# A change to a kernel

A Trainium2 kernel in raw Bass. Each change is traced through the code before it is run; then its result is given, and at the end why.

## The inputs

From the reference program:

~~~python
D_MODEL = 2048
BATCH = 1
SEQ = 256
DEPTH = 1
DEC_BATCH = 8
DEC_SEQ = 8
PAST_LEN = 2048
PAGE_SIZE = 128
CONV_W = D_MODEL // 4
NSA_W = D_MODEL // 2
MLSTM_W = D_MODEL // 4
MIX_W = CONV_W + NSA_W + MLSTM_W
CONV_K = 3
HEAD_DIM = 64
NSA_HEADS = NSA_W // HEAD_DIM
NSA_KV_HEADS = 4
NSA_GROUP = NSA_HEADS // NSA_KV_HEADS
CMP_STRIDE = 16
CMP_BLOCK = 2 * CMP_STRIDE
SEL_BLOCK = 64
SEL_TOPN = 16
WINDOW = 512
SEL_QBLOCK = 64
WIN_QBLOCK = 128
MLSTM_HEADS = 4
MLSTM_DH = MLSTM_W // MLSTM_HEADS
MLSTM_CHUNK = 64
PEER_HEADS = 8
PEER_NKEYS = 128
PEER_EXPERTS = PEER_NKEYS * PEER_NKEYS
PEER_DKEY = 256
PEER_TOPK = 16
PEER_TBLOCK = 128
RMS_EPS = 1e-6
MASK_BIG = 1e9
SPLIT_SIZES = (CONV_W, CONV_W, CONV_W, NSA_W, 6 * NSA_KV_HEADS * HEAD_DIM, 3 * NSA_HEADS,
               MLSTM_W, MLSTM_W, MLSTM_W, MLSTM_W, MLSTM_HEADS, MLSTM_HEADS)
IN_COLS = sum(SPLIT_SIZES)
kernel_name = 'hymba_conv_nsa_mlstm_peer_step'
~~~

The reference program's inputs, by name, type and shape:

~~~text
x_prompt: float32 [1, 256, 2048]
x_sample: float32 [8, 8, 2048]
cache_nsa_kv: float32 [1, 160, 128, 4, 4, 64]
state_win_kv: float32 [1, 8, 512, 2, 4, 64]
state_conv: float32 [1, 8, 2, 512]
state_mlstm_C: float32 [1, 8, 4, 128, 128]
state_mlstm_n: float32 [1, 8, 4, 128]
state_mlstm_m: float32 [1, 8, 4]
page_table: int32 [8, 16]
norm1_g: float32 [1, 2048]
w_in: float32 [1, 2048, 6200]
conv_w: float32 [1, 3, 512]
mlstm_gate_b: float32 [1, 2, 4]
mlstm_norm_g: float32 [1, 512]
w_out: float32 [1, 2048, 2048]
norm2_g: float32 [1, 2048]
peer_wq: float32 [1, 2048, 2048]
peer_subkeys: float32 [1, 8, 2, 128, 128]
peer_u: float32 [1, 16384, 2048]
peer_v: float32 [1, 16384, 2048]
final_norm_g: float32 [2048]
~~~

## The kernel

This version passes the check below. Parts that the changes do not touch are left out, as marked.

~~~python
from contextlib import ExitStack
import numpy as np
import concourse.bass as bass
from concourse import mybir
F32 = mybir.dt.float32
I32 = mybir.dt.int32
BF16 = mybir.dt.bfloat16
U32 = mybir.dt.uint32
ALU = mybir.AluOpType
ACT = mybir.ActivationFunctionType
AX = mybir.AxisListType.X
P = 128
D = 2048
SEQ, DEC_B, DEC_S = 256, 8, 8
PAST, PAGE = 2048, 128
NPAGE = PAST // PAGE
CONV_W, NSA_W, ML_W = 512, 1024, 512
HD, KVH, GRP = 64, 4, 4
HEADS = KVH * GRP
WIN = 512
MH, DH = 4, 128
PH, NKEY, TOPK = 8, 128, 16
EPS = 1e-6
NEG = -1e30
BIG = 1e9
GELU_C = 2.0 * (2.0 / np.pi) ** 0.5
GELU_K = 0.044715
CB, CC, CH = 0, 512, 1024
ZQ = 1536
ZKV = 2560
ZG = 4096
ZMQ, ZMK, ZMV, ZMO = 4144, 4656, 5168, 5680
ZMI, ZMF = 6192, 6196
ZC = 6200
TILES = 3
ROWS = [128, 128, 64]
KT = D // P
WC = 512
NFULL = ZC // WC
TAIL = ZC - NFULL * WC
NSLOT = 4
KS = KT // NSLOT
W_IN, W_REST = 4 * NFULL, 32
NBUF, NBUF_END = 4, 8
V_MID = [64, 128]
EXPERTS = PH * TOPK
COLS = [EXPERTS, EXPERTS, EXPERTS // 2]
def gather_order():
    order = [("u", 0, c) for c in range(COLS[0])]
    order += [("v", 0, c) for c in range(V_MID[0])]
    order += [("u", 1, c) for c in range(COLS[1])]
    order += [("v", 0, c) for c in range(V_MID[0], V_MID[1])]
    end = len(order)
    order += [("u", 2, c) for c in range(COLS[2])]
    order += [("v", 0, c) for c in range(V_MID[1], COLS[0])]
    order += [("v", t, c) for t in (1, 2) for c in range(COLS[t])]
    assert end % NBUF == 0
    slot = [p % NBUF if p < end else (p - end) % NBUF_END for p in range(len(order))]
    before = [slot[:p].count(b) for p, b in enumerate(slot)]
    freed = [max([q + 1 for q in range(p) if slot[q] == b], default=0) for p, b in enumerate(slot)]
    return order, slot, before, freed
# ... lines 62 to 100 left out
    def __init__(self, eng):
        self.eng, self.n = eng, {}
    def own(self, ins, sem):
        self.n[sem] = self.n.get(sem, 0) + 1
        ins.then_inc(sem, 1)
        self.eng.wait_ge(sem, self.n[sem])
def bc(ap, shape):
    return ap.to_broadcast(shape)
def hybrid_step(nc, at, ncol, const, x_prompt, x_sample, cache_nsa_kv, state_win_kv, state_conv, state_mlstm_C,
# ... lines 110 to 114 left out
    with ExitStack() as ctx:
        def sem(name):
            return ctx.enter_context(nc.semaphore(name))
        CONST = 0
        SMALL = CONST + ncol
        R_BUF = SMALL + 1600
        R_H = R_BUF + NBUF * D
        R_ACC = R_H + 2 * D
        R_PROD = R_ACC + D
        R_X = R_PROD + D // 2
        R_XT = R_X + D
        R_Y = R_XT + D
        R_SKT = R_Y + D
        R_RING = R_SKT + D
        R_Z = R_RING + NSLOT * KS * WC
        R_TEMP = R_Z + 2 * ZC
        ARENA = 53200
        arena = ctx.enter_context(nc.sbuf_tensor("arena", [P, ARENA], F32))
        def mem(start, cols):
            assert start + cols <= ARENA
            return arena[:, start:start + cols]
        def mem3(start, a, b):
            return mem(start, a * b).rearrange("p (a b) -> p a b", a=a)
        KONST = mem(CONST, ncol)
        X, XT, Y = mem(R_X, D), mem3(R_XT, KT, P), mem(R_Y, D)
        QP = mem3(R_Y, 16, P)
        RING = mem(R_RING, NSLOT * KS * WC).rearrange("p (s k n) -> p s k n", s=NSLOT, k=KS)
        TAILW = mem3(R_RING, KT, TAIL)
        Z = [mem(R_Z, ZC), mem(R_Z + ZC, ZC), mem(R_Z, ZC)]
        G2B = [z[:, 0:D] for z in Z]
        XS, XTS = mem(R_Z + ZC, D), mem3(R_Y, KT, 64)
        STAGE = mem3(R_Y + 1024, 2, WC)
        SKT = mem3(R_SKT, 16, P)
        SK = mem3(R_Z + ZC, 16, P)
        BUF = [mem(R_BUF + D * n, D) for n in range(NBUF)] + [mem(R_RING + D * n, D) for n in range(NBUF_END - NBUF)]
        H = [mem(R_H, D), mem(R_H + D, D), mem(R_H, D)]
        ACC = [mem(R_ACC, D), mem(R_Z + ZC, D), X]
        HALF = mem(R_Y, D)
        PROD = mem(R_PROD, D // 2).bitcast(BF16)
        GE1, GE2 = mem(R_PROD, EXPERTS), mem(R_PROD + EXPERTS, EXPERTS)
        PP = mem(R_RING, 2048).rearrange("p (u g n) -> p u g n", u=2, g=4)
        PPT = mem3(R_RING + 2048, 2, 512)
        PCM, PCT = mem(R_RING + 3072, 256), mem(R_RING + 3328, 256)
        VBD = mem3(R_RING + 3584, 2, 512)
        KC = mem3(R_RING + 4608, 2, 16)
        OTMP = mem(R_RING + 4640, 256)
        CREP = mem3(R_RING + 4896, 2, 128)
        CW = [mem3(R_X, 3, 512)] * 2 + [mem3(R_Z + ZC + 3072, 3, 512)]
        QT, KTS, KTW = mem3(R_TEMP, 8, P), mem3(R_TEMP + 1024, 2, SEQ), mem3(R_TEMP + 1536, 2, SEQ)
        MQT = mem3(R_TEMP + 2048, MH, P)
        MKT = mem3(R_TEMP + 2560, MH, SEQ)
        MD, MW, MWT, DG = (mem(R_TEMP + 3584 + 256 * n, 256) for n in range(4))
        KW = mem3(R_TEMP + 4608, 2, DH)
        HN = mem(R_TEMP + 4864, DH)
        CP = mem(R_TEMP + 4992, DH)
        N32 = mem(R_TEMP + 5120, DH)
        ZERO2 = mem(R_TEMP + 5248, 512)
        PAGES = [mem(R_Z + ZC + 1024 * g, 1024) for g in range(6)] + [mem(R_RING + 1024 * g, 1024) for g in range(8)] \
            + [mem(R_XT + 1024 * g, 1024) for g in range(2)]
        WINP = [Z[2][:, ZQ + 512 * w:ZQ + 512 * w + 512] for w in range(2)] + [mem(R_X + 512 * w, 512) for w in range(2)]
        QTS = mem3(R_X + 1024, 8, 64)
        KTN = mem(R_X + 1536, 256).rearrange("p (b i n) -> p b i n", b=2, i=2)
        OROW = mem3(R_X + 1792, 3, 64)
        SS, SW, PC = mem(R_TEMP, 2056), mem(R_TEMP + 2056, 520), mem(R_TEMP + 2576, 128)
        KTG, PTB = mem3(R_TEMP + 2704, 2, 512), mem3(R_TEMP + 3728, 2, 512)
        CK, CV = mem3(R_TEMP + 4752, 2, 128), mem(R_TEMP + 5008, 256)
        QB, VN = mem3(R_TEMP + 5264, 2, 128), mem3(R_TEMP + 5520, 2, 256)
        assert R_TEMP + 6032 <= ARENA
        OS = [mem(R_XT, 1024), mem(R_XT + 1024, 1024), mem(R_Z + ZC + 4608, 1024)]
        MC, VB, QCM = (mem3(R_Z + ZC + 1024 * n, DEC_B, DH) for n in range(3))
        SC, SCW = mem3(R_RING, 16, P), mem3(R_RING + D, 16, P)
        CAND, CANDW = mem3(R_RING + 2 * D, PH, 256), mem3(R_RING + 3 * D, PH, 256)
        OH = mem(R_XT, D)
        TV, TIF = mem3(R_Y, 16, TOPK), mem3(R_Y + 256, 16, TOPK)
        TI = mem3(R_Y + 512, 16, TOPK).bitcast(U32)
        CVAL, FHI, FLO, E1, E2 = (mem3(R_Y + 768 + 128 * n, PH, TOPK) for n in range(5))
        CPOS, CHI, CLO = (mem3(R_Y + 1408 + 128 * n, PH, TOPK).bitcast(U32) for n in range(3))
        GSUM = mem(R_Y + 1792, PH)
        GFB = mem(R_Z + ZC + 2 * D, D)
        XSQ = mem(R_TEMP + 3584, D)
        JUNK = [XSQ, mem(R_Z + ZC + D, D)]
        def k_(name):
            a, b = at[name]
            return KONST[:, a:b]
        small_at = [SMALL]
        def small(cols):
            a = small_at[0]
            small_at[0] += cols
            assert small_at[0] <= R_BUF, small_at[0] - SMALL
            return arena[:, a:a + cols]
        def small3(a, b):
            return small(a * b).rearrange("p (a b) -> p a b", a=a)
        G1T, G2T, GB = small(KT), small(KT), small(8)
        ss, rstd = small(4), small(4)
        WAITED = small(1)
        GATE = small(48)
        PT_ROW = small(128).bitcast(I32)
# ... lines 212 to 217 left out
        DECD, DECB = small3(MH, DEC_B), small3(MH, DEC_B)
        NT, NO = small(32), small(36)
        EIDX, GG = small3(TILES, EXPERTS).bitcast(I32), small3(TILES, EXPERTS)
        DOTS = small(EXPERTS)
        ps = ctx.enter_context(nc.psum_tensor("ps", [P, 8, 512], F32))
        ld_const, ld_x, ld_small, ld_pt = sem("ld_const"), sem("x_in"), sem("ld_small"), sem("ld_page_table")
        v_own, a_own, a_xn = sem("vector_step_done"), sem("x_ss_or_root"), sem("x_scaled")
        v_rstd1, t_x, v_xt = sem("rstd1_ready"), sem("x_transposed"), sem("xt_stored")
# ... lines 226 to 228 left out
        ld_xs, a_zs, st_z, ld_z = sem("sample_x_in"), sem("sample_z_staged"), [sem("sample_z_stored%d" % n) for n in range(2)], sem("sample_z_in")
# ... lines 230 to 255 left out
        ld_g2, ld_gf, ld_sk, t_sk, v_sk, a_qp, t_sc, a_sc = (
            sem("norm2_g_in"), sem("final_g_in"), sem("subkeys_in"), sem("subkeys_transposed"), sem("subkeys_t_stored"),
            sem("peer_q_stored"), sem("key_scores_done"), sem("key_scores_stored"))
        v_cd, a_cd, v_route, v_acc0 = sem("candidates_shifted"), sem("gates_exp"), sem("routes_ready"), sem("peer_sum_starts")
# ... lines 260 to 264 left out
        SCALE = HD ** -0.5
        YB = CONV_W
        YM = CONV_W + NSA_W
        UNITS = [(br, kv) for br in (1, 2) for kv in range(KVH)]
        NU = len(UNITS)
        UT0 = [0, NU]
        rows = lambda t: slice(0, ROWS[t])
        W0, W1 = [0, W_IN + W_REST], [W_IN, 2 * W_IN + W_REST, 2 * W_IN + 2 * W_REST]
        ORDER, SLOT, BEFORE, FREED = gather_order()
        def w_part(w, c, part):
            return w[0].rearrange("(k p) n -> p k n", p=P)[:, KS * part:KS * part + KS, bass.ts(c, WC)]
# ... lines 276 to 281 left out
                def selected_keys(g):
                    for hp in range(2):
                        for q in range(4):
                            last = nc.tensor.transpose(ps[:, (2, 4)[g % 2] + hp, q * 128:q * 128 + 128],
                                                       PAGES[4 * g + q][:, 512 + hp * 128:640 + hp * 128], ident)
                    last.then_inc(t_kt, 1)
# ... lines 288 to 389 left out
            def unit_scores(n):
                br, kv = UNITS[n]
                hp, e = kv // 2, kv % 2
                w = (t + 1) * P
                keys = (KTS, KTW)[br - 1]
                if n >= 2:
                    pe.wait_ge(v_um, NU * t + n - 1)
                for g in range(GRP):
                    out = ps[:, 2 * (n % 2) + g // 2, (g % 2) * 256:(g % 2) * 256 + w]
                    last = nc.tensor.matmul(out, QT[64 * e:64 * e + 64, hp * 4 + g, :], keys[64 * e:64 * e + 64, hp, 0:w], start=True, stop=True)
                last.then_inc(t_us, 1)
# ... lines 401 to 468 left out
                    def pages(b, part, done):
                        for g in range(NPAGE):
                            page = sp.value_load(PT_ROW[0:1, bass.ds(b * NPAGE + g, 1)], min_val=0, max_val=cache_nsa_kv.shape[1] - 1)
                            sp.dma_start(PAGES[g][:, part], cache_nsa_kv[0].rearrange("g p a h d -> g p (a h d)")[bass.ds(page, 1)]
                                         .rearrange("g p n -> (g p) n")[:, part]).then_inc(done, 16)
                    def window(b):
                        for w in range(4):
                            sp.dma_start(WINP[w], state_win_kv[0].rearrange("b (w p) a h d -> b w p (a h d)", p=P)[bass.ds(b, 1), w]
                                         .rearrange("b p n -> (b p) n")).then_inc(win_in, 16)
                    def values(b):
                        sp.wait_ge(t_pv, b * 7 + 7)
                        for n in range(2):
                            sp.dma_start(VN[0:8, n, :], new_kv.rearrange("(b s) n -> b s n", s=8)[bass.ds(b, 1), :, 768 + 512 * n:1024 + 512 * n]
                                         .rearrange("b s n -> (b s) n")).then_inc(vnew_in, 16)
                        pages(b, slice(768, 1024), pv_in)
                    def branches(b):
                        sp.wait_ge(v_or, b + 2)
                        for n in range(3):
                            sp.dma_start(branch_out[n].rearrange("b q h d -> b h q d")[bass.ds(b, 1)].rearrange("b h q d -> (b h) q d"),
                                         OROW[:, n, :]).then_inc(st_or, 16)
# ... lines 489 to 577 left out
        def _(pe):
            ident, ones, comp = k_("ident"), k_("ones"), k_("compress")
            pe.wait_ge(ld_const, 16)
            def transposed(t, src, done, bank=0):
                r = ROWS[t]
                for j in range(4):
                    for q in range(4):
                        k = 4 * j + q
                        last = nc.tensor.transpose(ps[:, bank + j, q * P:q * P + r], src[0:r, k * P:(k + 1) * P], ident[0:r, 0:r])
                    last.then_inc(done, 1)
            for t in range(TILES):
# ... lines 589 to 629 left out
                def mlstm_qk():
                    for n, o in ((0, ZMQ), (1, ZMK)):
                        for h in range(MH):
                            last = nc.tensor.transpose(ps[:, 3 + 2 * n, h * P:h * P + r], z[0:r, o + h * P:o + h * P + P], ident[0:r, 0:r])
                        last.then_inc(t_mt, 1)
# ... lines 635 to 731 left out
                for c in range(4):
                    if c >= 2:
                        pe.wait_ge(a_qp, 16 * t + 4 * c - 4)
                    for s in range(NSLOT):
# ... lines 736 to 738 left out
                        for j in range(4):
                            for k in range(KS):
                                last = nc.tensor.matmul(ps[:, 4 * ((c + 1) % 2) + j, 0:r], RING[:, s, k, j * P:j * P + P], XT[:, KS * s + k, 0:r],
                                                        start=(s == 0 and k == 0), stop=(s == 3 and k == KS - 1))
                        last.then_inc(w_used, 1)
                pe.wait_ge(a_qp, 16 * t + 16)
                for j in range(4):
                    for q in range(4):
                        last = nc.tensor.matmul(ps[0:r, j, q * P:q * P + P], QP[:, 4 * j + q, 0:r], SKT[:, 4 * j + q], start=True, stop=True)
                    last.then_inc(t_sc, 1)
        @block.scalar
        def _(act):
            act.sem_inc(a_z, 4)
            act.sem_inc(a_zs, 4)
            def gelu_exp(t):
                act.wait_ge(v_ge, t + 1)
                nc.scalar.activation(GE1[:, 0:COLS[t]], GE1[:, 0:COLS[t]], ACT.Exp, scale=-GELU_C).then_inc(a_ge, 1)
            for t in range(TILES):
                m, r, z = ROWS[t], rows(t), Z[t]
                for u, x in ([(0, X)], [(1, X), (2, XS)], [])[t]:
                    act.wait_ge(ld_x, 16 * u + 16) if u < 2 else act.wait_ge(ld_xs, 16)
                    nc.scalar.activation(XSQ[rows(u)], x[rows(u)], ACT.Square, accum_out=ss[rows(u), 0:1]).then_inc(a_own, 1)
                    act.wait_ge(v_rstd1, 2 * u + 1)
                    nc.scalar.activation(rstd[rows(u), 0:1], ss[rows(u), 0:1], ACT.Sqrt).then_inc(a_own, 1)
                    act.wait_ge(v_rstd1, 2 * u + 2)
                    nc.scalar.activation(x[rows(u)], x[rows(u)], ACT.Copy, scale=rstd[rows(u), 0:1]).then_inc(a_xn, 1)
                    act.wait_ge(a_xn, u + 1)
                if t < 2:
                    for c in range(NFULL + 1):
                        o, w = c * WC, WC if c < NFULL else TAIL
                        act.wait_ge(w_used, W0[t] + 4 * c + 4) if c < NFULL else act.wait_ge(z_done, t + 1)
                        nc.scalar.copy(z[r, o:o + w], ps[r, 4 + c % 4, 0:w]).then_inc(a_z, 1)
                        if t:
                            if c >= 2:
                                act.wait_ge(st_z[c % 2], 16 * (c // 2))
                            nc.scalar.copy(STAGE[rows(2), c % 2, 0:w], ps[rows(2), c % 4, 0:w]).then_inc(a_zs, 1)
                            act.wait_ge(a_zs, c + 5)
                            act.dma_start(z_rows[:, o:o + w], STAGE[rows(2), c % 2, 0:w]).then_inc(st_z[c % 2], 16)
                    act.wait_ge(a_z, 13 * t + 17)
                    if t:
                        gelu_exp(0)
                else:
                    act.wait_ge(ld_z, 16)
                nc.scalar.activation(GATE[r], z[r, ZG:ZG + 48], ACT.Exp, scale=-1.0).then_inc(a_gate, 1)
                nc.scalar.activation(z[r, ZMO:ZMO + 512], z[r, ZMO:ZMO + 512], ACT.Exp, scale=-1.0).then_inc(a_sig, 1)
                def mlstm_qk():
                    for bank, out in ((3, MQT[:, :, 0:m]), (5, MKT[:, :, P * (t % 2):P * (t % 2) + m])):
                        act.wait_ge(t_mt, 2 * t + 1 + bank // 5)
                        nc.scalar.copy(out, ps[:, bank].rearrange("p (h n) -> p h n", h=MH)[:, :, 0:m]).then_inc(a_mt, 1)
                if t < 2:
                    mlstm_qk()
                    act.wait_ge(v_pcm, t + 1)
                    nc.scalar.activation(PCM, PCM, ACT.Exp, scale=SCALE).then_inc(a_pce, 1)
                    def unit_exp(n):
                        act.wait_ge(v_um, NU * t + n + 1)
                        for g in range(GRP):
                            row = PP[:, n % 2, g, 0:(t + 1) * P]
                            nc.scalar.activation(row, row, ACT.Exp, bias=pmx[:, n % 2, g:g + 1], scale=SCALE,
                                                 accum_out=psm[:, n % 2, g:g + 1]).then_inc(a_ue, 1)
# ... lines 798 to 808 left out
                            def at_batch(per, more):
                                return bb * (2 * per) + (x * per + more)
# ... lines 811 to 813 left out
                            def keys(g):
                                act.wait_ge(t_kt, at_batch(5, g + 1))
                                if g == 2:
                                    act.wait_ge(t_wins, at_batch(1, 1))
                                elif g > 2:
                                    act.wait_ge(t_sel, at_batch(4, g - 2))
                                bank = (4, 2)[g % 2]
                                nc.scalar.copy((KTG, PTB)[g % 2], ps[:, bank:bank + 2, :]).then_inc(a_kt, 1)
                            def probs(n):
                                act.wait_ge(t_pt, at_batch(7, n + 1))
                                act.wait_ge(t_pv, at_batch(7, n + 6))
                                if n == 0:
                                    nc.scalar.copy(PTB[:, 0, 0:128], ps[:, 4, 0:128]).then_inc(a_pt, 1)
                                elif n == 2:
                                    nc.scalar.copy(PTB[0:8, 0, 0:256], ps[0:8, 4, 0:256]).then_inc(a_pt, 1)
                                else:
                                    nc.scalar.copy(PTB[:, n % 2, :], ps[:, 4 + n % 2, :]).then_inc(a_pt, 1)
# ... lines 831 to 853 left out
                for h in range(MH):
# ... lines 855 to 857 left out
                    act.wait_ge(t_mwt, MH * t + h + 1)
                    nc.scalar.copy(MWT[r, 0:w], ps[r, 2, 0:w]).then_inc(a_mwt, 1)
                if t == 1:
                    act.wait_ge(v_wl, 1)
# ... lines 862 to 866 left out
                act.wait_ge(v_ssq, t + 1)
                nc.scalar.activation(SSQ[r, t], SSQ[r, t], ACT.Sqrt).then_inc(a_ssq, 1)
                for j in range(4):
                    act.wait_ge(t_y, 4 * t + j + 1)
                    nc.scalar.copy(XT[:, 4 * j:4 * j + 4, 0:m], ps[:, j].rearrange("p (q n) -> p q n", q=4)[:, :, 0:m]).then_inc(a_yt, 1)
                act.wait_ge(v_x1, 4 * t + 4)
                nc.scalar.activation(Y[r], X[r], ACT.Square, accum_out=ss[r, 1:2]).then_inc(a_ss2, 1)
                act.wait_ge(v_ss2, 2 * t + 1)
                nc.scalar.activation(rstd[r, 1:2], ss[r, 1:2], ACT.Sqrt).then_inc(a_ss2, 1)
                act.wait_ge(v_ss2, 2 * t + 2)
                nc.scalar.activation(H[t][r], X[r], ACT.Copy, scale=rstd[r, 1:2]).then_inc(a_h, 1)
                for k in range(KT):
                    if k % 4 == 0:
                        act.wait_ge(t_h, 4 * t + k // 4 + 1)
                    nc.scalar.activation(XT[:, k, 0:m], ps[:, k // 4, (k % 4) * P:(k % 4) * P + m], ACT.Copy, scale=G2T[:, k:k + 1]).then_inc(a_ht, 1)
                for c in range(4):
                    act.wait_ge(w_used, W1[t] + 16 + 4 * c + 4)
                    for j in range(4):
                        nc.scalar.copy(QP[:, 4 * c + j, 0:m], ps[:, 4 * ((c + 1) % 2) + j, 0:m]).then_inc(a_qp, 1)
                for j in range(4):
                    act.wait_ge(t_sc, 4 * t + j + 1)
                    nc.scalar.copy(SC[r, 4 * j:4 * j + 4], ps[r, j].rearrange("p (q n) -> p q n", q=4)).then_inc(a_sc, 1)
                act.wait_ge(v_cd, t + 1)
                nc.scalar.activation(GG[r, t], GG[r, t], ACT.Exp).then_inc(a_cd, 1)
            gelu_exp(2)
            for t in range(TILES):
                r = rows(t)
                act.wait_ge(v_x2, t + 1)
                nc.scalar.activation(JUNK[t % 2][r], ACC[t][r], ACT.Square, accum_out=ss[r, t:t + 1]).then_inc(a_ss3, 1)
                act.wait_ge(v_ss3, t + 1)
                nc.scalar.activation(rstd[r, t:t + 1], ss[r, t:t + 1], ACT.Sqrt).then_inc(a_ss3, 1)
        @block.vector
        def _(dve):
            cnt = Counts(dve)
            taken = [0]
            def own(ins, plain=False):
                cnt.own(ins, v_own)
                if plain:
                    nc.vector.memset(WAITED, 0.0)
            def take(n):
                for p in range(taken[0], taken[0] + n):
                    kind, t, c = ORDER[p]
                    rows_in = BUF[SLOT[p]]
                    dve.wait_ge(g_in[SLOT[p]], 16 * BEFORE[p] + 16)
                    if kind == "u":
                        nc.vector.tensor_tensor_reduce(out=PROD, in0=rows_in, in1=H[t], scale=1.0, scalar=0.0, op0=ALU.mult,
                                                       op1=ALU.add, accum_out=DOTS[:, c:c + 1]).then_inc(g_used, 1)
                    else:
                        nc.vector.scalar_tensor_tensor(out=ACC[t], in0=rows_in, scalar=GG[:, t, c:c + 1], in1=ACC[t],
                                                       op0=ALU.mult, op1=ALU.add).then_inc(g_used, 1)
                    dve.wait_ge(g_used, p + 1)
                taken[0] += n
# ... lines 919 to 936 left out
            def gates(t):
                n = slice(0, COLS[t])
                own(nc.vector.tensor_tensor(GE1[:, n], DOTS[:, n], DOTS[:, n], ALU.mult))
                own(nc.vector.tensor_scalar(GE1[:, n], GE1[:, n], GELU_K, 1.0, ALU.mult, ALU.add))
                nc.vector.tensor_tensor(GE1[:, n], GE1[:, n], DOTS[:, n], ALU.mult).then_inc(v_ge, 1)
                dve.wait_ge(a_ge, t + 1)
                own(nc.vector.tensor_scalar(GE2[:, n], GE1[:, n], 1.0, None, ALU.add))
                own(nc.vector.reciprocal(GE2[:, n], GE2[:, n]))
                own(nc.vector.tensor_tensor(GE2[:, n], GE2[:, n], DOTS[:, n], ALU.mult))
                own(nc.vector.tensor_tensor(GG[:, t, n], GE2[:, n], GG[:, t, n], ALU.mult))
            def first_mean(t):
                dve.wait_ge(a_own, 2 * t + 1)
                nc.vector.tensor_scalar(ss[rows(t), 0:1], ss[rows(t), 0:1], 1.0 / D, EPS, ALU.mult, ALU.add).then_inc(v_rstd1, 1)
            def first_rstd(t):
                dve.wait_ge(a_own, 2 * t + 2)
                nc.vector.reciprocal(rstd[rows(t), 0:1], rstd[rows(t), 0:1]).then_inc(v_rstd1, 1)
            def besides_head(t, h):
                r, z = rows(t), Z[t]
                u = [z[r, ZQ + 512:ZQ + 1024], z[r, CH:CH + 512], z[r, CC:CC + 512]]
                if h == 0:
                    o = z[r, ZMO:ZMO + 512]
                    dve.wait_ge(a_sig, t + 1)
                    dve.wait_ge(ld_g, 16 * t + 16)
                    own(nc.vector.tensor_scalar(o, o, 1.0, None, ALU.add))
                    own(nc.vector.reciprocal(o, o))
                    own(nc.vector.tensor_tensor(o, o, z[r, ZQ:ZQ + 512], ALU.mult))
                elif h == 1:
                    dve.wait_ge(ld_u, 32 * t + 32)
                    dve.wait_ge(ld_cw, 16 * t + 16)
                    own(nc.vector.tensor_tensor(u[0], u[0], CW[t][r, 0], ALU.mult))
                    own(nc.vector.tensor_tensor(u[1], u[1], CW[t][r, 1], ALU.mult))
                elif h == 2:
                    own(nc.vector.tensor_tensor(u[2], u[2], CW[t][r, 2], ALU.mult))
                    own(nc.vector.tensor_tensor(u[0], u[0], u[1], ALU.add))
                else:
                    own(nc.vector.tensor_tensor(u[0], u[0], u[2], ALU.add))
                    own(nc.vector.tensor_tensor(Y[r, 0:512], z[r, CB:CB + 512], u[0], ALU.mult))
            def best(r, vals, idx, src, work, n):
                for first in (True, False):
                    k = slice(0, 8) if first else slice(8, 16)
                    for i in range(n):
                        ins = nc.vector.max(vals[r, i, k], (src if first else work)[r, i])
                    own(ins)
                    for i in range(n):
                        ins = nc.vector.max_index(idx[r, i, k], vals[r, i, k], (src if first else work)[r, i])
                        if first:
                            ins = nc.vector.match_replace(work[r, i], vals[r, i, k], src[r, i], NEG)
                    own(ins)
            dve.wait_ge(ld_const, 16)
            own(nc.vector.memset(NO, 0.0))
            for t in range(TILES):
# ... lines 988 to 992 left out
                if t == 1:
                    first_mean(2)
                    first_rstd(2)
                for u, xt, bank in ([(0, XT, 0)], [(1, XT, 0), (2, XTS, 4)], [])[t]:
                    n = ROWS[u]
                    for j in range(4):
                        dve.wait_ge(t_x, 4 * u + j + 1)
                        nc.vector.tensor_tensor(xt[:, 4 * j:4 * j + 4, 0:n], ps[:, bank + j].rearrange("p (q n) -> p q n", q=4)[:, :, 0:n],
                                                bc(G1T[:, 4 * j:4 * j + 4].unsqueeze(2), [P, 4, n]), ALU.mult).then_inc(v_xt, 1)
                if t == 1:
                    for i in range(W_IN):
# ... lines 1004 to 1017 left out
                if t < 2:
                    nc.vector.tensor_copy(mem3(R_TEMP + 1024, 4, SEQ)[:, :, P * t:P * t + P], ps[:, 2].rearrange("p (i n) -> p i n", i=4)).then_inc(v_qk, 1)
                else:
                    nc.vector.tensor_copy(KTN.rearrange("p b i n -> p (b i) n"), ps[:, 2].rearrange("p (i n) -> p i n", i=4)[:, :, 0:64]).then_inc(v_qk, 1)
# ... lines 1022 to 1065 left out
                    def unit_mask(n):
                        if n >= 2:
                            dve.wait_ge(t_ut, UT0[t] + (t + 1) * (n - 1))
                        dve.wait_ge(t_us, NU * t + n + 1)
                        src = ps[:, 2 * (n % 2):2 * (n % 2) + 2].rearrange("p b (g n) -> p (b g) n", n=256)
                        if t:
                            own(nc.vector.tensor_copy(PP[:, n % 2, :, 0:P], src[:, :, 0:P]))
                        own(nc.vector.tensor_tensor(PP[:, n % 2, :, t * P:t * P + P], src[:, :, t * P:t * P + P],
                                                    bc(k_("causal").unsqueeze(1), [P, GRP, P]), ALU.add))
                        own(nc.vector.reduce_max(pmx[:, n % 2], PP[:, n % 2, :, 0:(t + 1) * P], AX))
                        nc.vector.tensor_scalar(pmx[:, n % 2], pmx[:, n % 2], -SCALE, None, ALU.mult).then_inc(v_um, 1)
# ... lines 1077 to 1285 left out
                if t == 0:
                    for j in range(4):
                        dve.wait_ge(t_sk, j + 1)
                        nc.vector.tensor_copy(SKT[:, 4 * j:4 * j + 4], ps[:, j].rearrange("p (q n) -> p q n", q=4)).then_inc(v_sk, 1)
                dve.wait_ge(a_ss2, 2 * t + 1)
                nc.vector.tensor_scalar(ss[r, 1:2], ss[r, 1:2], 1.0 / D, EPS, ALU.mult, ALU.add).then_inc(v_ss2, 1)
                dve.wait_ge(a_ss2, 2 * t + 2)
                nc.vector.reciprocal(rstd[r, 1:2], rstd[r, 1:2]).then_inc(v_ss2, 1)
                dve.wait_ge(t_h, 4 * t + 4)
                dve.wait_ge(ld_g2, 16 * t + 16)
                own(nc.vector.tensor_tensor(H[t][r], H[t][r], G2B[t][r], ALU.mult))
                if t:
                    take(20)
                else:
                    nc.vector.tensor_copy(ACC[0], X).then_inc(v_acc0, 1)
                    dve.wait_ge(v_acc0, 1)
                tv = lambda c: TV[r].rearrange("p (h c) k -> p c h k", c=2)[:, c]
                ti = lambda c: TIF[r].rearrange("p (h c) k -> p c h k", c=2)[:, c]
                dve.wait_ge(a_sc, 4 * t + 4)
                best(r, TV, TI, SC, SCW, 16)
                own(nc.vector.tensor_copy(TIF[r], TI[r]))
                own(nc.vector.tensor_tensor(CAND[r].rearrange("p h (i j) -> p h i j", i=TOPK), bc(tv(0).unsqueeze(3), [m, PH, TOPK, TOPK]),
                                            bc(tv(1).unsqueeze(2), [m, PH, TOPK, TOPK]), ALU.add))
                best(r, CVAL, CPOS, CAND, CANDW, PH)
                g = GG[r, t].rearrange("p (h k) -> p h k", h=PH)
                nc.vector.tensor_tensor(g, CVAL[r], bc(CVAL[r, :, 0:1], [m, PH, TOPK]), ALU.subtract).then_inc(v_cd, 1)
                own(nc.vector.tensor_scalar(CHI[r], CPOS[r], 4, None, ALU.logical_shift_right))
                own(nc.vector.tensor_scalar(CLO[r], CPOS[r], 15, None, ALU.bitwise_and))
                own(nc.vector.tensor_copy(FHI[r], CHI[r]))
                own(nc.vector.tensor_copy(FLO[r], CLO[r]))
                for c, rank, num in ((0, FHI, E1), (1, FLO, E2)):
                    oh = OH[r].rearrange("p (h k i) -> p h k i", h=PH, k=TOPK)
                    own(nc.vector.tensor_tensor(OH[r].rearrange("p (x i) -> p x i", i=TOPK), bc(k_("iota16")[r].unsqueeze(1), [m, 128, TOPK]),
                                                bc(rank[r].rearrange("p h k -> p (h k)").unsqueeze(2), [m, 128, TOPK]), ALU.is_equal))
                    own(nc.vector.tensor_tensor(oh, oh, bc(ti(c).unsqueeze(2), [m, PH, TOPK, TOPK]), ALU.mult))
                    own(nc.vector.reduce_sum(num[r].rearrange("p h k -> p (h k)"), OH[r].rearrange("p (x i) -> p x i", i=TOPK), AX))
                own(nc.vector.scalar_tensor_tensor(out=EIDX[r, t], in0=E1[r].rearrange("p h k -> p (h k)"), scalar=float(NKEY),
                                                   in1=E2[r].rearrange("p h k -> p (h k)"), op0=ALU.mult, op1=ALU.add))
                if t == 2:
                    own(nc.vector.tensor_copy(EIDX[64:P, 2, 0:64], EIDX[r, 2, 64:P]))
                    own(nc.vector.tensor_copy(H[2][64:P], H[2][r]))
                dve.sem_inc(v_route, 1)
                if t == 0:
                    first_mean(1)
# ... lines 1330 to 1332 left out
                own(nc.vector.tensor_tensor(g, g, bc(GSUM[r].unsqueeze(2), [m, PH, TOPK]), ALU.mult))
                if t == 0:
                    first_rstd(1)
                if t == 2:
                    own(nc.vector.memset(X[64:P], 0.0))
                    own(nc.vector.tensor_copy(GG[64:P, 2, 0:64], GG[r, 2, 64:P]))
            def final_norm(t):
                x2, c, r = ACC[t][rows(t)], slice(t, t + 1), rows(t)
                dve.wait_ge(a_ss3, 2 * t + 1)
                nc.vector.tensor_scalar(ss[r, c], ss[r, c], 1.0 / D, EPS, ALU.mult, ALU.add).then_inc(v_ss3, 1)
                if t < 2:
                    take(2)
                dve.wait_ge(a_ss3, 2 * t + 2)
                own(nc.vector.reciprocal(rstd[r, c], rstd[r, c]))
                nc.vector.scalar_tensor_tensor(out=x2, in0=x2, scalar=rstd[r, c], in1=GFB[r], op0=ALU.mult, op1=ALU.mult).then_inc(v_out, 1)
            take(COLS[2])
            gates(2)
# ... lines 1350 to 1360 left out
            own(nc.vector.tensor_copy(HALF[rows(2)], X[64:P]))
            nc.vector.tensor_tensor(X[rows(2)], X[rows(2)], HALF[rows(2)], ALU.add).then_inc(v_x2, 1)
            final_norm(2)
        @block.gpsimd
        def _(pool):
            tables = {"u": peer_u[0], "v": peer_v[0]}
            for p, (kind, t, c) in enumerate(ORDER):
                if kind == "u" and c == 0:
                    pool.wait_ge(v_route, t + 1)
                if FREED[p]:
                    pool.wait_ge(g_used, FREED[p])
                nc.gpsimd.indirect_dma_start(BUF[SLOT[p]], None, tables[kind], bass.IndirectOffsetOnAxis(EIDX[:, t, c:c + 1].bitcast(U32), 0)
                                             ).then_inc(g_in[SLOT[p]], 16)
_INS = ["x_prompt", "x_sample", "cache_nsa_kv", "state_win_kv", "state_conv", "state_mlstm_C", "state_mlstm_n",
        "state_mlstm_m", "page_table", "norm1_g", "w_in", "conv_w", "mlstm_gate_b", "mlstm_norm_g", "w_out", "norm2_g",
        "peer_wq", "peer_subkeys", "peer_u", "peer_v", "final_norm_g"]
_OUTS = [("y_prompt", (1, 256, 2048)), ("y_sample", (8, 8, 2048)), ("p_rows", (1, 1, 256, 4, 4, 64)),
# ... lines 1378 to 1380 left out
def kernel(**inputs):
# ... lines 1382 to 1386 left out
    args = [nc.dram_tensor("in_const_dram", const.shape, F32, kind="ExternalInput").ap()]
    for name in _INS:
        a = np.ascontiguousarray(inputs[name])
        arrays["in_%s_dram" % name] = a
        args.append(nc.dram_tensor("in_%s_dram" % name, a.shape, mybir.dt.from_np(a.dtype), kind="ExternalInput").ap())
    for name, shape in _OUTS:
        args.append(nc.dram_tensor("out_%s_dram" % name, shape, F32, kind="ExternalOutput").ap())
    for name, shape in (("new_kv", (64, 1536)), ("conv_ext", (340, 512)), ("branch_out", (3, 8, 8, 16, 64)), ("x2_rows", (2, 128, 2048)), ("z_rows", (64, ZC))):
        args.append(nc.dram_tensor(name, shape, F32, kind="Internal").ap())
# ... lines 1396 to 1399 left out
~~~

## The check

Each version is built for the chip and then run in the instruction-level simulator with its race detector on. The run must end, and the outputs must be finite and agree with the reference within bounds. A version can fail by a data race, a semaphore race, a deadlock, NaN or inf, wrong values, a read of memory that it has not written, or a refusal by the build. The simulator fills memory that was never written with NaN and refuses most reads of bytes that still belong to an earlier tile. The race detector takes semaphore waits and drains, with what follows from them, as order. Queue order serves between TensorE's matmuls and transposes, except in the row-tile case below; on another engine it does not order a compute instruction's write after an earlier compute instruction's read, whatever the distance. It also counts as data races, when nothing orders them, two engines on one PSUM bank and 32-partition quadrant, reads included; two matmuls from different row tiles of one tiling mode into one bank and quadrant; and two Pool instructions in which different Q7 cores both read or both write the same 16 partitions, the cores being counted from each operand's start partition. A wait on an engine's compute instruction covers its earlier compute instructions. Most reads of SBUF or PSUM bytes last written under another tensor's name are refused, padding included.

## Change 1, to the kernel above

~~~diff
--- before.py
+++ after.py
@@ -182,16 +182,17 @@
         assert R_TEMP + 6032 <= ARENA
         OS = [mem(R_XT, 1024), mem(R_XT + 1024, 1024), mem(R_Z + ZC + 4608, 1024)]
         MC, VB, QCM = (mem3(R_Z + ZC + 1024 * n, DEC_B, DH) for n in range(3))
-        SC, SCW = mem3(R_RING, 16, P), mem3(R_RING + D, 16, P)
-        CAND, CANDW = mem3(R_RING + 2 * D, PH, 256), mem3(R_RING + 3 * D, PH, 256)
-        OH = mem(R_XT, D)
-        TV, TIF = mem3(R_Y, 16, TOPK), mem3(R_Y + 256, 16, TOPK)
-        TI = mem3(R_Y + 512, 16, TOPK).bitcast(U32)
-        CVAL, FHI, FLO, E1, E2 = (mem3(R_Y + 768 + 128 * n, PH, TOPK) for n in range(5))
-        CPOS, CHI, CLO = (mem3(R_Y + 1408 + 128 * n, PH, TOPK).bitcast(U32) for n in range(3))
-        GSUM = mem(R_Y + 1792, PH)
+        R_PAIR = R_Z + ZC + D
+        SC = [mem3(R_PAIR + 512 * n, 4, P) for n in range(2)]
+        SCW, CAND = mem3(R_PAIR + 1024, 4, P), mem3(R_PAIR + 1536, 2, 256)
+        CANDW, OH = mem3(R_TEMP, 2, 256), mem(R_TEMP + 512, 512)
+        TV, TIF = mem3(R_TEMP + 3584, 16, TOPK), mem3(R_TEMP + 3840, 16, TOPK)
+        TI = mem3(R_TEMP + 4096, 16, TOPK).bitcast(U32)
+        CVAL, FHI, FLO, E1, E2 = (mem3(R_TEMP + 4352 + 128 * n, PH, TOPK) for n in range(5))
+        CPOS, CHI, CLO = (mem3(R_TEMP + 5248 + 128 * n, PH, TOPK).bitcast(U32) for n in range(3))
+        GSUM = mem(R_TEMP + 5632, PH)
         GFB = mem(R_Z + ZC + 2 * D, D)
-        XSQ = mem(R_TEMP + 3584, D)
+        XSQ = mem(R_H + D, D)
         JUNK = [XSQ, mem(R_Z + ZC + D, D)]
         def k_(name):
             a, b = at[name]
@@ -269,6 +270,8 @@
         NU = len(UNITS)
         UT0 = [0, NU]
         rows = lambda t: slice(0, ROWS[t])
+        N1 = [slice(0, 1), slice(2, 3), slice(3, 4)]
+        R1, R2 = [1, 3, 4], [2, 5, 6]
         W0, W1 = [0, W_IN + W_REST], [W_IN, 2 * W_IN + W_REST, 2 * W_IN + 2 * W_REST]
         ORDER, SLOT, BEFORE, FREED = gather_order()
         def w_part(w, c, part):
@@ -729,23 +732,28 @@
                 pe.wait_ge(a_h, t + 1)
                 transposed(t, H[t], t_h)
                 pe.wait_ge(v_x1, 4 * t + 4)
+                def pair_scores(c):
+                    pe.wait_ge(a_qp, 4 * t + c + 1)
+                    if c >= 2:
+                        pe.wait_ge(a_sc, 4 * t + c - 1)
+                    for q in range(4):
+                        last = nc.tensor.matmul(ps[0:r, 6 + c % 2, q * P:q * P + P], QP[:, 4 * c + q, 0:r], SKT[:, 4 * c + q], start=True, stop=True)
+                    last.then_inc(t_sc, 1)
                 for c in range(4):
                     if c >= 2:
-                        pe.wait_ge(a_qp, 16 * t + 4 * c - 4)
+                        pe.wait_ge(a_qp, 4 * t + c - 1)
                     for s in range(NSLOT):
                         if c == 0:
                             pe.wait_ge(a_ht, 16 * t + 4 * s + 4)
                         pe.wait_ge(w_slot[s], 4 * W1[t] + 64 + 16 * c + 16)
                         for j in range(4):
                             for k in range(KS):
-                                last = nc.tensor.matmul(ps[:, 4 * ((c + 1) % 2) + j, 0:r], RING[:, s, k, j * P:j * P + P], XT[:, KS * s + k, 0:r],
-                                                        start=(s == 0 and k == 0), stop=(s == 3 and k == KS - 1))
+                                last = nc.tensor.matmul(ps[:, 4 + c % 2, j * P:j * P + r], RING[:, s, k, j * P:j * P + P], XT[:, KS * s + k, 0:r],
+                                                        start=(s == 0 and j == 0 and k == 0), stop=(s == 3 and j == 3 and k == KS - 1))
                         last.then_inc(w_used, 1)
-                pe.wait_ge(a_qp, 16 * t + 16)
-                for j in range(4):
-                    for q in range(4):
-                        last = nc.tensor.matmul(ps[0:r, j, q * P:q * P + P], QP[:, 4 * j + q, 0:r], SKT[:, 4 * j + q], start=True, stop=True)
-                    last.then_inc(t_sc, 1)
+                    if c:
+                        pair_scores(c - 1)
+                pair_scores(3)
         @block.scalar
         def _(act):
             act.sem_inc(a_z, 4)
@@ -753,16 +761,23 @@
             def gelu_exp(t):
                 act.wait_ge(v_ge, t + 1)
                 nc.scalar.activation(GE1[:, 0:COLS[t]], GE1[:, 0:COLS[t]], ACT.Exp, scale=-GELU_C).then_inc(a_ge, 1)
+            def first_square(u):
+                act.wait_ge(ld_x, 16 * u + 16) if u < 2 else act.wait_ge(ld_xs, 16)
+                nc.scalar.activation(XSQ[rows(u)], (X, X, XS)[u][rows(u)], ACT.Square, accum_out=ss[rows(u), N1[u]]).then_inc(a_own, 1)
+            def first_root(u):
+                act.wait_ge(v_rstd1, R1[u])
+                nc.scalar.activation(rstd[rows(u), N1[u]], ss[rows(u), N1[u]], ACT.Sqrt).then_inc(a_own, 1)
+            def first_scale(u):
+                x = (X, X, XS)[u][rows(u)]
+                act.wait_ge(v_rstd1, R2[u])
+                nc.scalar.activation(x, x, ACT.Copy, scale=rstd[rows(u), N1[u]]).then_inc(a_xn, 1)
+                act.wait_ge(a_xn, u + 1)
             for t in range(TILES):
                 m, r, z = ROWS[t], rows(t), Z[t]
-                for u, x in ([(0, X)], [(1, X), (2, XS)], [])[t]:
-                    act.wait_ge(ld_x, 16 * u + 16) if u < 2 else act.wait_ge(ld_xs, 16)
-                    nc.scalar.activation(XSQ[rows(u)], x[rows(u)], ACT.Square, accum_out=ss[rows(u), 0:1]).then_inc(a_own, 1)
-                    act.wait_ge(v_rstd1, 2 * u + 1)
-                    nc.scalar.activation(rstd[rows(u), 0:1], ss[rows(u), 0:1], ACT.Sqrt).then_inc(a_own, 1)
-                    act.wait_ge(v_rstd1, 2 * u + 2)
-                    nc.scalar.activation(x[rows(u)], x[rows(u)], ACT.Copy, scale=rstd[rows(u), 0:1]).then_inc(a_xn, 1)
-                    act.wait_ge(a_xn, u + 1)
+                if t == 0:
+                    first_square(0)
+                    first_root(0)
+                    first_scale(0)
                 if t < 2:
                     for c in range(NFULL + 1):
                         o, w = c * WC, WC if c < NFULL else TAIL
@@ -879,13 +894,26 @@
                     if k % 4 == 0:
                         act.wait_ge(t_h, 4 * t + k // 4 + 1)
                     nc.scalar.activation(XT[:, k, 0:m], ps[:, k // 4, (k % 4) * P:(k % 4) * P + m], ACT.Copy, scale=G2T[:, k:k + 1]).then_inc(a_ht, 1)
+                def scores_out(c):
+                    act.wait_ge(t_sc, 4 * t + c + 1)
+                    if c >= 2:
+                        act.wait_ge(v_route, 4 * t + c - 1)
+                    nc.scalar.copy(SC[c % 2][r], ps[r, 6 + c % 2].rearrange("p (q n) -> p q n", q=4)).then_inc(a_sc, 1)
                 for c in range(4):
                     act.wait_ge(w_used, W1[t] + 16 + 4 * c + 4)
-                    for j in range(4):
-                        nc.scalar.copy(QP[:, 4 * c + j, 0:m], ps[:, 4 * ((c + 1) % 2) + j, 0:m]).then_inc(a_qp, 1)
-                for j in range(4):
-                    act.wait_ge(t_sc, 4 * t + j + 1)
-                    nc.scalar.copy(SC[r, 4 * j:4 * j + 4], ps[r, j].rearrange("p (q n) -> p q n", q=4)).then_inc(a_sc, 1)
+                    nc.scalar.copy(QP[:, 4 * c:4 * c + 4, 0:m], ps[:, 4 + c % 2].rearrange("p (j n) -> p j n", j=4)[:, :, 0:m]).then_inc(a_qp, 1)
+                    if c:
+                        scores_out(c - 1)
+                    if t == 0 and c == 2:
+                        first_square(1)
+                        first_square(2)
+                if t == 0:
+                    first_root(1)
+                    first_root(2)
+                scores_out(3)
+                if t == 0:
+                    first_scale(1)
+                    first_scale(2)
                 act.wait_ge(v_cd, t + 1)
                 nc.scalar.activation(GG[r, t], GG[r, t], ACT.Exp).then_inc(a_cd, 1)
             gelu_exp(2)
@@ -944,12 +972,12 @@
                 own(nc.vector.reciprocal(GE2[:, n], GE2[:, n]))
                 own(nc.vector.tensor_tensor(GE2[:, n], GE2[:, n], DOTS[:, n], ALU.mult))
                 own(nc.vector.tensor_tensor(GG[:, t, n], GE2[:, n], GG[:, t, n], ALU.mult))
-            def first_mean(t):
-                dve.wait_ge(a_own, 2 * t + 1)
-                nc.vector.tensor_scalar(ss[rows(t), 0:1], ss[rows(t), 0:1], 1.0 / D, EPS, ALU.mult, ALU.add).then_inc(v_rstd1, 1)
-            def first_rstd(t):
-                dve.wait_ge(a_own, 2 * t + 2)
-                nc.vector.reciprocal(rstd[rows(t), 0:1], rstd[rows(t), 0:1]).then_inc(v_rstd1, 1)
+            def first_mean(u):
+                dve.wait_ge(a_own, R1[u])
+                nc.vector.tensor_scalar(ss[rows(u), N1[u]], ss[rows(u), N1[u]], 1.0 / D, EPS, ALU.mult, ALU.add).then_inc(v_rstd1, 1)
+            def first_rstd(u):
+                dve.wait_ge(a_own, R2[u])
+                nc.vector.reciprocal(rstd[rows(u), N1[u]], rstd[rows(u), N1[u]]).then_inc(v_rstd1, 1)
             def besides_head(t, h):
                 r, z = rows(t), Z[t]
                 u = [z[r, ZQ + 512:ZQ + 1024], z[r, CH:CH + 512], z[r, CC:CC + 512]]
@@ -982,6 +1010,36 @@
                         if first:
                             ins = nc.vector.match_replace(work[r, i], vals[r, i, k], src[r, i], NEG)
                     own(ins)
+            def route_pair(t, c):
+                m, r, sets, hs = ROWS[t], rows(t), slice(4 * c, 4 * c + 4), slice(2 * c, 2 * c + 2)
+                tv = lambda x: TV[r, sets].rearrange("p (h x) k -> p x h k", x=2)[:, x]
+                ti = lambda x: TIF[r, sets].rearrange("p (h x) k -> p x h k", x=2)[:, x]
+                flat = lambda a: a[r, hs].rearrange("p h k -> p (h k)")
+                best(r, TV[:, sets], TI[:, sets], SC[c % 2], SCW, 4)
+                own(nc.vector.tensor_copy(TIF[r, sets], TI[r, sets]))
+                own(nc.vector.tensor_tensor(CAND[r].rearrange("p h (i j) -> p h i j", i=TOPK), bc(tv(0).unsqueeze(3), [m, 2, TOPK, TOPK]),
+                                            bc(tv(1).unsqueeze(2), [m, 2, TOPK, TOPK]), ALU.add))
+                best(r, CVAL[:, hs], CPOS[:, hs], CAND, CANDW, 2)
+                own(nc.vector.tensor_scalar(CHI[r, hs], CPOS[r, hs], 4, None, ALU.logical_shift_right))
+                own(nc.vector.tensor_scalar(CLO[r, hs], CPOS[r, hs], 15, None, ALU.bitwise_and))
+                own(nc.vector.tensor_copy(FHI[r, hs], CHI[r, hs]))
+                own(nc.vector.tensor_copy(FLO[r, hs], CLO[r, hs]))
+                for x, rank, num in ((0, FHI, E1), (1, FLO, E2)):
+                    oh, ohf = OH[r].rearrange("p (h k i) -> p h k i", h=2, k=TOPK), OH[r].rearrange("p (x i) -> p x i", i=TOPK)
+                    own(nc.vector.tensor_tensor(ohf, bc(k_("iota16")[r].unsqueeze(1), [m, 32, TOPK]),
+                                                bc(flat(rank).unsqueeze(2), [m, 32, TOPK]), ALU.is_equal))
+                    own(nc.vector.tensor_tensor(oh, oh, bc(ti(x).unsqueeze(2), [m, 2, TOPK, TOPK]), ALU.mult))
+                    own(nc.vector.reduce_sum(flat(num), ohf, AX))
+                if t < 2:
+                    nc.vector.scalar_tensor_tensor(out=EIDX[r, t, 32 * c:32 * c + 32], in0=flat(E1), scalar=float(NKEY), in1=flat(E2),
+                                                   op0=ALU.mult, op1=ALU.add).then_inc(v_route, 1)
+                else:
+                    for odd in range(2):
+                        o = (64 * odd + 16 * c, 64 * odd + 16 * c + 16)
+                        own(nc.vector.scalar_tensor_tensor(out=EIDX[r, 2, o[0]:o[1]], in0=E1[r, 2 * c + odd], scalar=float(NKEY),
+                                                           in1=E2[r, 2 * c + odd], op0=ALU.mult, op1=ALU.add))
+                    nc.vector.tensor_copy(EIDX[64:P, 2, 16 * c:16 * c + 16], EIDX[r, 2, o[0]:o[1]]).then_inc(v_route, 1)
+                dve.wait_ge(v_route, 4 * t + c + 1)
             dve.wait_ge(ld_const, 16)
             own(nc.vector.memset(NO, 0.0))
             for t in range(TILES):
@@ -990,9 +1048,6 @@
                     first_mean(0)
                     first_rstd(0)
                     dve.wait_ge(ld_small, 48)
-                if t == 1:
-                    first_mean(2)
-                    first_rstd(2)
                 for u, xt, bank in ([(0, XT, 0)], [(1, XT, 0), (2, XTS, 4)], [])[t]:
                     n = ROWS[u]
                     for j in range(4):
@@ -1294,48 +1349,35 @@
                 dve.wait_ge(t_h, 4 * t + 4)
                 dve.wait_ge(ld_g2, 16 * t + 16)
                 own(nc.vector.tensor_tensor(H[t][r], H[t][r], G2B[t][r], ALU.mult))
-                if t:
-                    take(20)
-                else:
+                if t == 0:
                     nc.vector.tensor_copy(ACC[0], X).then_inc(v_acc0, 1)
                     dve.wait_ge(v_acc0, 1)
-                tv = lambda c: TV[r].rearrange("p (h c) k -> p c h k", c=2)[:, c]
-                ti = lambda c: TIF[r].rearrange("p (h c) k -> p c h k", c=2)[:, c]
-                dve.wait_ge(a_sc, 4 * t + 4)
-                best(r, TV, TI, SC, SCW, 16)
-                own(nc.vector.tensor_copy(TIF[r], TI[r]))
-                own(nc.vector.tensor_tensor(CAND[r].rearrange("p h (i j) -> p h i j", i=TOPK), bc(tv(0).unsqueeze(3), [m, PH, TOPK, TOPK]),
-                                            bc(tv(1).unsqueeze(2), [m, PH, TOPK, TOPK]), ALU.add))
-                best(r, CVAL, CPOS, CAND, CANDW, PH)
+                if t == 2:
+                    own(nc.vector.tensor_copy(H[2][64:P], H[2][r]))
+                for c in range(4):
+                    if t:
+                        take((10, 4, 3, 3)[c])
+                    dve.wait_ge(a_sc, 4 * t + c + 1)
+                    route_pair(t, c)
+                    if t == 0 and c == 1:
+                        first_mean(1)
+                        first_mean(2)
+                    if t == 0 and c == 2:
+                        first_rstd(1)
+                        first_rstd(2)
                 g = GG[r, t].rearrange("p (h k) -> p h k", h=PH)
                 nc.vector.tensor_tensor(g, CVAL[r], bc(CVAL[r, :, 0:1], [m, PH, TOPK]), ALU.subtract).then_inc(v_cd, 1)
-                own(nc.vector.tensor_scalar(CHI[r], CPOS[r], 4, None, ALU.logical_shift_right))
-                own(nc.vector.tensor_scalar(CLO[r], CPOS[r], 15, None, ALU.bitwise_and))
-                own(nc.vector.tensor_copy(FHI[r], CHI[r]))
-                own(nc.vector.tensor_copy(FLO[r], CLO[r]))
-                for c, rank, num in ((0, FHI, E1), (1, FLO, E2)):
-                    oh = OH[r].rearrange("p (h k i) -> p h k i", h=PH, k=TOPK)
-                    own(nc.vector.tensor_tensor(OH[r].rearrange("p (x i) -> p x i", i=TOPK), bc(k_("iota16")[r].unsqueeze(1), [m, 128, TOPK]),
-                                                bc(rank[r].rearrange("p h k -> p (h k)").unsqueeze(2), [m, 128, TOPK]), ALU.is_equal))
-                    own(nc.vector.tensor_tensor(oh, oh, bc(ti(c).unsqueeze(2), [m, PH, TOPK, TOPK]), ALU.mult))
-                    own(nc.vector.reduce_sum(num[r].rearrange("p h k -> p (h k)"), OH[r].rearrange("p (x i) -> p x i", i=TOPK), AX))
-                own(nc.vector.scalar_tensor_tensor(out=EIDX[r, t], in0=E1[r].rearrange("p h k -> p (h k)"), scalar=float(NKEY),
-                                                   in1=E2[r].rearrange("p h k -> p (h k)"), op0=ALU.mult, op1=ALU.add))
-                if t == 2:
-                    own(nc.vector.tensor_copy(EIDX[64:P, 2, 0:64], EIDX[r, 2, 64:P]))
-                    own(nc.vector.tensor_copy(H[2][64:P], H[2][r]))
-                dve.sem_inc(v_route, 1)
-                if t == 0:
-                    first_mean(1)
                 dve.wait_ge(a_cd, t + 1)
                 own(nc.vector.reduce_sum(GSUM[r], g, AX))
                 own(nc.vector.reciprocal(GSUM[r], GSUM[r]))
-                own(nc.vector.tensor_tensor(g, g, bc(GSUM[r].unsqueeze(2), [m, PH, TOPK]), ALU.mult))
-                if t == 0:
-                    first_rstd(1)
-                if t == 2:
+                if t < 2:
+                    own(nc.vector.tensor_tensor(g, g, bc(GSUM[r].unsqueeze(2), [m, PH, TOPK]), ALU.mult))
+                else:
+                    own(nc.vector.tensor_tensor(CVAL[r], g, bc(GSUM[r].unsqueeze(2), [m, PH, TOPK]), ALU.mult))
+                    for odd in range(2):
+                        own(nc.vector.tensor_copy(GG[64 * odd:64 * odd + 64, 2, 0:64].rearrange("p (c k) -> p c k", k=TOPK),
+                                                  CVAL[r].rearrange("p (c x) k -> p x c k", x=2)[:, odd]))
                     own(nc.vector.memset(X[64:P], 0.0))
-                    own(nc.vector.tensor_copy(GG[64:P, 2, 0:64], GG[r, 2, 64:P]))
             def final_norm(t):
                 x2, c, r = ACC[t][rows(t)], slice(t, t + 1), rows(t)
                 dve.wait_ge(a_ss3, 2 * t + 1)
@@ -1365,8 +1407,8 @@
         def _(pool):
             tables = {"u": peer_u[0], "v": peer_v[0]}
             for p, (kind, t, c) in enumerate(ORDER):
-                if kind == "u" and c == 0:
-                    pool.wait_ge(v_route, t + 1)
+                if kind == "u" and c % (COLS[t] // 4) == 0:
+                    pool.wait_ge(v_route, 4 * t + c // (COLS[t] // 4) + 1)
                 if FREED[p]:
                     pool.wait_ge(g_used, FREED[p])
                 nc.gpsimd.indirect_dma_start(BUF[SLOT[p]], None, tables[kind], bass.IndirectOffsetOnAxis(EIDX[:, t, c:c + 1].bitcast(U32), 0)
~~~

### Trace

1. The diff, in order.
- Overlays: `SC` becomes two 512-column halves at `R_PAIR = R_Z + ZC + D`, followed by `SCW` and `CAND`. `CANDW` and `OH` go to `R_TEMP`, and `TV` to `GSUM` go to `R_TEMP+3584..5640`. `XSQ` moves to `R_H + D`, which is `H[1]`.
- `N1`, `R1`, `R2`: columns and semaphore values for the first norm.
- PE: query projection into bank `4 + c % 2`, scores into bank `6 + c % 2`, `a_qp` at 4 per tile.
- ACT: `first_square/root/scale`; those of rows 1 and 2 move into tile 0. `scores_out` is new.
- DVE: `first_mean/rstd`, `route_pair`, `take((10,4,3,3)[c])`, new `GG` layout for tile 2.
- Pool: waits on `v_route` by quarters.

2. Projection. Each bank holds four 128-column blocks, in loop order s, j, k. Only s=0, j=0, k=0 has `start`. The Trainium skill's PSUM page says this clears the whole bank's bits on the quadrants written, here all four since M=128. At s=0, j=1, k=0 the bits are clear, so the matmul overwrites; at s=1, j=0 they are set, so it adds. In tile 2 the columns are `j*128..j*128+64`, and the ACT copy takes `0:m` of each. The sums are right.

3. Bank reuse. c=2 reuses bank 4 after `a_qp >= 4t+1` (the copy of c=0), and c=3 reuses bank 5 after `4t+2`. `pair_scores(2)` reuses bank 6 after `a_sc >= 4t+1`, and `pair_scores(3)` reuses bank 7 after `4t+2`. Bank 4 or 5 is never read while PE writes it. `SKT` is stored by DVE before its `v_ss2` increments, which ACT awaits before `a_h`, which PE awaits: ordered.

4. Does the ACT/DVE interleave in tile 0 deadlock? ACT: QP0; QP1, scores 0; QP2, scores 1, squares 1 and 2 (`a_own` 3, 4); QP3, scores 2 (needs `v_route` 1); roots (need `v_rstd1` 3, 4); scores 3 (needs `v_route` 2); scales (need 5, 6). DVE: pair 0, pair 1, means (need `a_own` 3, 4), pair 2, rstds (need 5, 6), pair 3. Each wait is met by an earlier item of the other list. `R1=[1,3,4]` and `R2=[2,5,6]` match both counts. The loads behind `ld_x` and `ld_xs` are left out; whether their SP waits can be met this early is not visible.

5. `SC` halves: `scores_out(2)` waits `v_route >= 4t+1`, which is pair 0 finished; c=3 waits 4t+2. Each pair's last DVE instruction makes the increment, and earlier ones are covered.

6. Gather buffers. `BUF[4..7]` lie on `RING` (8192 columns). The `v_route` wait of tile 2's first `u` gathers is now met at 9, when the ring may still feed c=2 or c=3. Can slot 4 be overwritten? `end` is 128+64+128+64=384. p=388 has slot 4 and `FREED` 0, but Pool first waits at p=387 for `g_used >= 384`. `take(COLS[2])` after the loop starts at 384, so the last `take(3)` of tile 2 reaches it. That take follows `route_pair(2, 2)`, which needed `a_sc` 11. `scores_out(2)` comes after ACT's wait on `w_used` of c=3. The ring is finished by then, which closes the overwrite.

7. Indices. In tile 2, pair c writes `EIDX[r,2,16c..]` for its even head, and its odd head at `64+16c..`, which is copied to partitions 64..127 at column 16c. `o` keeps the odd value after the loop, so the copy reads the right columns. `GG` puts head `2c+odd` at rows `64*odd`, columns `16c..16c+16`: the same map. Pool's c=16 waits for 8+1+1=10, which is pair 1. Each column is written before its gather. `H[2][64:P]` is copied before any tile-2 `u` take.

8. Overlays. `CANDW` and `OH` take `R_TEMP+0..1024`, which is `QT`, rebuilt per tile; `KTS`, `KTW`, `MKT` lie in 1024..2048 and 2560..3584, untouched. `E2` ends at 4992 and `CPOS` begins at 5248, so `CP` and `N32` are skipped. The old `XSQ` already overwrote 3584..5632 at the start of tile 1, so state there could not outlive tile 0; `GSUM` adds eight columns of `ZERO2`, whose writes are left out. `R_PAIR` in tile 1 covers columns 2048..4096 of `Z[1]`; any DMA store from there, and its completion wait, is left out.

9. `XSQ` on `H[1]`. The first reader of `H[1]` as data is tile 1, and ACT rewrites it there after `first_scale`, whose `v_rstd1` waits rest on the squares' `a_own`. `JUNK[0]` is written after `v_x2`, when all uses of `H[1]` are done.

10. The two squares themselves. `first_square(1)` writes `XSQ[rows(1)]`, partitions 0..127 of `R_H+D`. The next ACT instruction is `first_square(2)`, writing `XSQ[rows(2)]`, partitions 0..63 of the same 2048 columns. What lies between? Only `act.wait_ge(ld_xs, 16)`, a load completion. No wait on `a_own >= 3` or `v_rstd1 >= 3` separates them: `first_root(1)` now comes after both squares and after QP3.

11. Could `ld_xs` imply `a_own` 3? For that the XS load would have to wait on a result of the square of X. In the old order the square of X was followed by `v_rstd1` waits 3 and 4, which rested on its `a_own`, before the square of XS, so the old code needed no such link; the SP lines are left out. DVE's `first_mean(1)` awaits `a_own` 3, but ACT hears of it only at `first_root(1)`, after the second square. The accumulators are safe, in `ss` columns 2 and 3. The discarded squares overlap: same engine, same bytes, two writes, adjacent in the queue.

12. Does queue order serve? The check takes waits and drains as order, and between compute instructions gives queue order only to TensorE's matmuls and transposes, the row-tile case apart. The VectorE page of the skill, which measured a read after a write there, finds back-to-back instructions not ordered without a semaphore. It does not speak of two ScalarE writes. The values would be unharmed, since nobody reads these squares, so any fault here is a race report only.

13. Weighing. The counts, banks, ring reuse and index maps close on quoted lines. What stays open is the pair of unsynchronised ScalarE writes to `XSQ`, present on every schedule, then the unseen stores from `Z[1]` and the unseen SP waits. The forecast is a data race on `XSQ` between the squares of X and XS in tile 0, with a pass the alternative if the detector accepts two queued writes of one engine.

Verdict before the run: it fails with a data race (chance of passing: 46 in 100).

### Result

The version failed with a data race.

~~~text
RaceCondition: Single-core race (core 0)
WRITE(arena) without proper synchronization with prior op WRITE(arena) which is Activation instruction #105, but this WRITE is only synchronized with Activation instructions through #101.
Prior Instruction I-4467 : ACT Activation wait:S[x_in]>=32 out=[dt.float32@arena_set+13232:[[53200, 128], [1, 2048]], dt.float32@arena_set+1434:[[53200, 128], [1, 1]]] in=[dt.float32@arena_set+18352:[[53200, 128], [1, 2048]], 0, 1, 0] func=ActivationFunctionType.Square  update:S[x_ss_or_root]++1
Current Instruction I-4469 : ACT Activation wait:S[sample_x_in]>=16 out=[dt.float32@arena_set+13232:[[53200, 64], [1, 2048]], dt.float32@arena_set+1435:[[53200, 64], [1, 1]]] in=[dt.float32@arena_set+40936:[[53200, 64], [1, 2048]], 0, 1, 0] func=ActivationFunctionType.Square  update:S[x_ss_or_root]++1
~~~

## Trying a fix

Steps 10 and 11 found this: I-4467 is `first_square(1)`, instruction #105, and I-4469 is `first_square(2)`, both writing `XSQ`; synchronization reaches only #101. A wait for `a_own` 3, the first square's completion count, before the second supplies the order.

~~~diff
--- before.py
+++ after.py
@@ -764,4 +764,6 @@
             def first_square(u):
                 act.wait_ge(ld_x, 16 * u + 16) if u < 2 else act.wait_ge(ld_xs, 16)
+                if u == 2:
+                    act.wait_ge(a_own, 3)
                 nc.scalar.activation(XSQ[rows(u)], (X, X, XS)[u][rows(u)], ACT.Square, accum_out=ss[rows(u), N1[u]]).then_inc(a_own, 1)
             def first_root(u):
~~~

`a_own` is 2 after the first root and reaches 3 only when the square of row block 1 completes, so the second write to `XSQ` is ordered. The awaited instruction precedes the wait on ACT, so no deadlock or count changes. The overlays on `R_PAIR` and `R_TEMP` against left-out page loads and stores remain the main risk: a second race there could have been hidden. Chance of passing: 66 in 100.

The patched version passed the check.

The run confirms that the wait on `a_own` 3 removes the reported race and that no second one was behind it; the patched version was not run on a chip. The wait orders the two writes truly, so it cures the fault. It gives up the back-to-back issue of the two ACT squares and keeps the rest of the change. A wait for `v_rstd1` 3 at the same place would also order them, untried.

## Why change 1 failed

The rule is in the check's own text: waits and drains, with what follows from them, count as order, and between compute instructions queue order serves only for TensorE's matmuls and transposes, except in the row-tile case. Before the change, the `v_rstd1` waits for the root and the scale of X stood between the squares of X and XS, and the first of them rested on the earlier square's `a_own`.

A chip would not be harmed, by the code: the squares are discarded, `H[1]` is rewritten in full before it is read, and the two sums go to different columns of `ss`. This is not run.

The trace in hindsight. The forecast was right, by the right cause. Step 10 decided it, with step 11 on whether `ld_xs` could carry the order and step 12 on a race report being the only effect; all three hold. The result settles that the load wait carries no order after the first square. The patched version, which adds one wait, settles for the check the doubts left open over early loads in step 4 and `Z[1]` stores in step 8, both of which rested on left-out lines.

To carry over. When a change regroups per-item steps so that two instructions of one non-TensorE engine write the same scratch, check which semaphore wait or drain used to order them and whether one still does, even if the scratch is never read.
